# A change to a kernel

A Trainium2 kernel in Tile. Each change is traced through the code before it is run; then its result is given, and at the end why.

## The inputs

From the reference program:

~~~python
D_MODEL = 1024
BATCH = 1
SEQ = 512
DEPTH = 2
GRID_W = 64
CTX_LEN = 256
HEAD_DIM = 64
MIX_WIDTH = D_MODEL
NA_WIDTH = MIX_WIDTH // 4
NA_HEADS = NA_WIDTH // HEAD_DIM
NA_WIN_ROWS = 8
NA_WIN_COLS = 16
SSD_WIDTH = MIX_WIDTH // 2
SSD_HEADDIM = 64
SSD_HEADS = SSD_WIDTH // SSD_HEADDIM
SSD_GROUPS = 2
SSD_HEADS_PER_GROUP = SSD_HEADS // SSD_GROUPS
SSD_STATE = 128
SSD_CONV = 5
SSD_CHUNK = 128
SSD_CONV_CH = SSD_WIDTH + 2 * SSD_GROUPS * SSD_STATE
GQA_WIDTH = MIX_WIDTH - NA_WIDTH - SSD_WIDTH
GQA_Q_HEADS = GQA_WIDTH // HEAD_DIM
GQA_KV_HEADS = GQA_Q_HEADS // 2
GQA_REP = GQA_Q_HEADS // GQA_KV_HEADS
Q_BLOCK = 128
ROPE_THETA = 10000.0
ROPE_PAIRS = HEAD_DIM // 4
NA_IN = 3 * NA_WIDTH
SSD_IN = SSD_WIDTH + SSD_CONV_CH + 2 * SSD_HEADS
GQA_IN = GQA_WIDTH + 2 * GQA_KV_HEADS * HEAD_DIM
IN_WIDTH = NA_IN + SSD_IN + GQA_IN
FFN_HIDDEN = -(-(8 * D_MODEL) // (3 * 256)) * 256
EPS = 1e-6
kernel_name = 'hybrid_na_ssd_gqa_dit_block'
def setup_inputs(seed: int = 0) -> dict:
    key = jax.random.key(seed)
    ks = jax.random.split(key, 26)
    f32 = jnp.float32
    L = DEPTH
    def nrm(k, shape, scale):
        return jax.random.normal(k, shape, f32) * scale
    dt0 = jnp.exp(jax.random.uniform(ks[12], (L, 2, SSD_HEADS), f32, math.log(1e-3), math.log(1e-1)))
    return {
        'x': nrm(ks[0], (BATCH, SEQ, D_MODEL), 1.0),
        'c': nrm(ks[1], (BATCH, D_MODEL), 1.0),
        'ctx': nrm(ks[2], (BATCH, CTX_LEN, D_MODEL), 1.0),
        'c_ctx': nrm(ks[3], (D_MODEL,), 1.0),
        'mod_w': nrm(ks[4], (L, D_MODEL, 6 * D_MODEL), 0.5 * D_MODEL ** -0.5),
        'mod_b': nrm(ks[5], (L, 6 * D_MODEL), 0.01),
        'norm_attn_w': 1.0 + nrm(ks[6], (L, D_MODEL), 0.05),
        'norm_ffn_w': 1.0 + nrm(ks[7], (L, D_MODEL), 0.05),
        'w_in': nrm(ks[8], (L, D_MODEL, IN_WIDTH), D_MODEL ** -0.5),
        'na_rpb': nrm(ks[9], (L, NA_HEADS, 2 * NA_WIN_ROWS - 1, 2 * NA_WIN_COLS - 1), 0.1),
        'ssd_conv_w': nrm(ks[10], (L, SSD_CONV, SSD_CONV_CH), SSD_CONV ** -0.5),
        'ssd_conv_b': nrm(ks[11], (L, SSD_CONV_CH), 0.01),
        'ssd_dt_bias': dt0 + jnp.log(-jnp.expm1(-dt0)),
        'ssd_a_log': jnp.log(jax.random.uniform(ks[13], (L, 2, SSD_HEADS), f32, 1.0, 16.0)),
        'ssd_d': 1.0 + nrm(ks[14], (L, SSD_HEADS), 0.05),
        'ssd_norm_w': 1.0 + nrm(ks[15], (L, SSD_WIDTH), 0.05),
        'q_norm_w': 1.0 + nrm(ks[16], (L, HEAD_DIM), 0.05),
        'k_norm_w': 1.0 + nrm(ks[17], (L, HEAD_DIM), 0.05),
        'w_out': nrm(ks[18], (L, MIX_WIDTH, D_MODEL), MIX_WIDTH ** -0.5),
        'ffn_w_gate': nrm(ks[19], (L, D_MODEL, FFN_HIDDEN), D_MODEL ** -0.5),
        'ffn_w_up': nrm(ks[20], (L, D_MODEL, FFN_HIDDEN), D_MODEL ** -0.5),
        'ffn_w_down': nrm(ks[21], (L, FFN_HIDDEN, D_MODEL), FFN_HIDDEN ** -0.5),
        'final_norm_w': 1.0 + nrm(ks[22], (D_MODEL,), 0.05),
    }
def setup_inputs(seed=0):
    import zlib
    import numpy as np
    out = dict(_drawn_inputs(seed))
    spreads = {}
    factors = {'mod_b': 3.386,
     'na_rpb': 35.344,
     'ssd_conv_b': 8.0,
     'ssd_d': 5.556,
     'ssd_norm_w': 3.674,
     'q_norm_w': 8.0,
     'k_norm_w': 8.0,
     'norm_ffn_w': 2.699}
    for name, (base, spread) in spreads.items():
        noise = np.random.default_rng([zlib.crc32(name.encode()), seed]).standard_normal(out[name].shape)
        drawn = base * np.exp(spread * noise) if base else spread * noise
        out[name] = __import__('jax').numpy.asarray(drawn.astype(out[name].dtype))
    for name, factor in factors.items():
        out[name] = (out[name] * factor).astype(out[name].dtype)
    return out
~~~

## The kernel

This version passes the check below. Parts that the changes do not touch are left out, as marked.

~~~python
import math
from contextlib import ExitStack
import concourse.bass as bass
import concourse.tile as tile
from concourse import mybir
from concourse._compat import with_exitstack
F32 = mybir.dt.float32
F32R = mybir.dt.float32r
AF = mybir.ActivationFunctionType
ALU = mybir.AluOpType
AX = mybir.AxisListType
P = 128
D = 1024
KB = 8
NX = 512
NC = 256
NT = NX + NC
NHID = 22
EPS = 1e-6
L = 2
@with_exitstack
def hybrid_kernel(ctx: ExitStack, tc: tile.TileContext, a, out, dbg=None):
    nc = tc.nc
    dbg = dbg or {}
    cst = ctx.enter_context(tc.tile_pool(name="cst", bufs=1))
    sb = ctx.enter_context(tc.tile_pool(name="sb", bufs=1))
    ps = ctx.enter_context(tc.tile_pool(name="ps", bufs=1, space=bass.MemoryType.PSUM))
    dr = ctx.enter_context(tc.tile_pool(name="dr", bufs=1, space=bass.MemoryType.DRAM))
    uid = [0]
    def nm(s):
        uid[0] += 1
        return f"{s}_{uid[0]}"
    def T(pool, tag, bufs, shape, dt=F32):
        return pool.tile(shape, dt, tag=tag, bufs=bufs, name=nm(tag))
    XT = ["KA", "KA", "KB", "KB", "QN", "QN", "PHA", "PHB"]
    HT = ["HY"] * 4 + ["HS"] * 4 + ["HZ"] * 4 + ["PHA"] * 2 + ["PHB"] * 2
    GT = ["GV"] * 2 + ["GX"] * 4 + ["GB"] * 2 + ["GT"] * 2 + ["GC"] * 2 + ["GK", "GR", "GR", "GR"]
    BUFS = {t: (XT + HT + GT).count(t) for t in XT + HT + GT}
    BUFS.update(XFB=2, YO=1, HD=1)
    def slot(tag, dt=F32, shape=(P, NT)):
        return T(sb, tag, BUFS[tag], list(shape), dt)
    def ma(shape=(P, 776), dt=F32):
        return T(sb, "MA", 2, list(shape), dt)
    def mb(shape=(P, 776), dt=F32):
        return T(sb, "MB", 2, list(shape), dt)
    def mc(shape, dt=F32):
        return T(sb, "MC", 1, list(shape), dt)
    def sa(shape=(P, 256), dt=F32):
        return T(sb, "SA", 2, list(shape), dt)
    def sb_(shape=(P, 256), dt=F32):
        return T(sb, "SB", 2, list(shape), dt)
    def tiny(n):
        if n <= 16:
            return T(sb, "tiny", 14, [P, n])
        return T(sb, "tiny36", 5, [P, n]) if n <= 36 else T(sb, "tiny96", 4, [P, n])
    turn = [0]
    def ps_s(i=None):
        if i is None:
            i = turn[0] = 1 - turn[0]
        return T(ps, f"S{i}", 1, [P, 1024])
    def ps_t():
        return T(ps, "PT", 2, [P, 512])
    def ps_sm():
        return T(ps, "sm", 2, [P, 512])
    class Split:
        def __init__(self):
            self.t = [ps_t(), None]
        def __getitem__(self, idx):
            c0, c1 = idx[1].start, idx[1].stop
            if c0 < 512:
                return self.t[0][:, c0:c1]
            if self.t[1] is None:
                self.t[1] = ps_sm()
            return self.t[1][:, c0 - 512 : c1 - 512]
    WB = {"wr": 2, "wh": 3, "wl": 3}
    V = nc.vector
    S = nc.scalar
    G = nc.gpsimd
    PE = nc.tensor
    POW = G
    c0 = cst.tile([P, 146], F32, name="c0", tag="c0")
    nc.sync.dma_start(c0, a["cpk0"])
    ident = c0[:, 0:P]
    cv = c0[:, P : P + 16]
    sel = c0[:, P + 16 : P + 18]
    ones = cst.tile([P, P], F32, name="ones", tag="ones")
    V.memset(ones, 1.0)
    mhalf = cst.tile([P, 64], F32, name="mhalf", tag="mhalf")
    V.memset(mhalf, -0.5)
    def load_consts():
        ncol = a["cpk1"].shape[1]
        c1 = cst.tile([P, ncol], F32, name="c1", tag="c1")
        nc.scalar.dma_start(c1, a["cpk1"])
        nrow = a["crow"].shape[1]
        c2 = cst.tile([P, nrow], F32, name="c2", tag="c2")
        nc.scalar.dma_start(c2, a["crow"].to_broadcast([P, nrow]))
        pos = [0, 0]
        def take(i, n):
            t = (c1, c2)[i][:, pos[i] : pos[i] + n]
            pos[i] += n
            return t
        r = {}
        for k in ("mod_b", "naw", "nfw", "convw", "convb", "ssdnw"):
            n = {"mod_b": 48, "naw": 8, "nfw": 8, "convw": 40, "convb": 8, "ssdnw": 4}[k]
            r[k] = [take(0, n) for _ in range(L)]
        r["masks"] = take(0, 4 * P)
        r["nam"] = take(0, 144)
        r["cosT"] = take(0, 256)
        r["sinT"] = take(0, 256)
        for k, n in (("dtb", 16), ("alog", 16), ("dsk", 8), ("qnw", 64), ("knw", 64)):
            r[k] = [take(1, n) for _ in range(L)]
        for l in range(L):
            V.tensor_scalar_mul(r["convw"][l], r["convw"][l], 0.5)
            V.tensor_scalar_mul(r["convb"][l], r["convb"][l], 0.5)
            V.tensor_scalar_mul(r["qnw"][l], r["qnw"][l], 0.125)
            S.activation(r["alog"][l], r["alog"][l], AF.Exp)
            V.tensor_scalar_mul(r["alog"][l], r["alog"][l], -1.0)
        return r
    cs = cst.tile([P, KB, 32], F32, name="cs", tag="cs")
    V.memset(cs, 0.0)
    sg0 = tiny(16)
    S.activation(sg0, cv, AF.Silu)
    V.tensor_copy(cs[:, :, 0:2], sg0.rearrange("p (k v) -> p k v", v=2))
    modT = [[None] * 12 for _ in range(L)]
    wtag = [0]
    def mod_loads(l, c, tags):
        w, k = [], 0
        for tag in tags:
            if tag in WB:
                wt, n = T(sb, tag, WB[tag], [P, 2, 512]), 2
            else:
                wt, n = T(sb, tag, BUFS[tag], [P, 1, 512]), 1
            src = a["mod_w"][l, k * P : (k + n) * P, c * 512 : (c + 1) * 512]
            nc.sync.dma_start(wt, src.rearrange("(k p) n -> p k n", p=P))
            w += [wt[:, i, :] for i in range(n)]
            k += n
        return w
    def mod_chunk(l, c, w=None):
        pm = ps_s()
        cc = T(sb, "cc", 1, [P, KB, 32])
        G.tensor_copy(out=cc, in_=cs)
        if w is None:
            w = mod_loads(l, c, [("wr", "wh", "wl")[(wtag[0] + i) % 3] for i in range(4)])
            wtag[0] += 4
        for k in range(KB):
            j = k % 4
            PE.matmul(
                pm[32 * j : 32 * j + 32, 0:512], lhsT=cc[:, k, :], rhs=w[k],
                start=(k < 4), stop=(k >= 4), tile_position=(0, 32 * j),
            )
        pt = pm[:, 512:520]
        for hf in range(2):
            ms = T(sb, "QF", 2, [P, 256])
            V.tensor_copy(ms, pm[:, hf * 256 : hf * 256 + 256])
            for s in range(2):
                o = 4 * hf + 2 * s
                PE.matmul(pt[:, o : o + 2], lhsT=ms[:, s * P : (s + 1) * P], rhs=sel, start=True, stop=True)
        m = cst.tile([P, 4, 2], F32, name=f"mod{l}_{c}", tag=f"mod{l}_{c}")
        V.tensor_tensor(
            m, pt.rearrange("p (s v) -> p s v", v=2),
            mod_b[l][:, 4 * c : 4 * c + 4].unsqueeze(2).to_broadcast([P, 4, 2]), ALU.add,
        )
        modT[l][c] = m
    def mod_ap(l, which, d, v):
        return modT[l][which * 2 + d // 4][:, d % 4, v : v + 1]
    def scale_tiles(l, which, nw):
        res = []
        for i in range(2):
            c = which * 2 + i
            t = cst.tile([P, 4, 2], F32, name=f"sc{l}_{c}", tag=f"sc{l}_{c}")
            V.scalar_tensor_tensor(
                t, modT[l][c], 1.0, nw[:, 4 * i : 4 * i + 4].unsqueeze(2).to_broadcast([P, 4, 2]),
                ALU.add, ALU.mult,
            )
            res.append(t)
        return res
    def rsqrt_small(ssq, n, inv):
        v = tiny(n)
        V.tensor_scalar(out=v, in0=ssq, scalar1=inv, scalar2=EPS, op0=ALU.mult, op1=ALU.add)
        return rsqrt(v, n)
    def rsqrt(v, n):
        y = tiny(n)
        POW.tensor_tensor(out=y, in0=v, in1=mhalf[:, 0:n], op=ALU.pow)
        t = tiny(n)
        V.scalar_tensor_tensor(t, y, -0.5, y, ALU.mult, ALU.mult)
        V.tensor_tensor(t, t, v, ALU.mult)
        r = tiny(n)
        V.scalar_tensor_tensor(r, t, 1.5, y, ALU.add, ALU.mult)
        return r
    def parts(ntok):
        return [(0, 0, NX)] + ([(1, NX, NT)] if ntok > NX else [])
    def split(hi, lo, src, scale=None):
        if scale is None:
            S.activation(hi, src, AF.Copy)
            V.tensor_tensor(lo, src, hi.bitcast(F32), ALU.subtract)
        else:
            S.activation(hi, src, AF.Copy, scale=scale)
            V.scalar_tensor_tensor(lo, src, scale, hi.bitcast(F32), ALU.mult, ALU.subtract)
    def h_tiles():
        return [slot(HT[d], F32R) for d in range(KB)], [slot(HT[8 + d], F32R) for d in range(KB)]
    def spread(rstd, n):
        pb = ps_sm()
        for tb in range(n // P):
            PE.matmul(
                pb[:, tb * P : (tb + 1) * P], lhsT=rstd[:, tb : tb + 1].to_broadcast([P, P]),
                rhs=ident, start=True, stop=True,
            )
        pbs = T(sb, "pr", 3, [P, NX])[:, 0:n]
        S.activation(pbs, pb[:, 0:n], AF.Copy)
        return pbs
    def make_h(l, xT, h, pbs, part, shi, sc):
        v, c0, c1 = part
        n = c1 - c0
        for d in range(KB):
            aside = d in (2, 4, 6)
            t1 = (mb if aside else ma)([P, NX])[:, 0:n]
# ... lines 217 to 226 left out
    def load_w(src, n):
        raw = T(sb, "wr", 2, [P, n])
        nc.sync.dma_start(raw, src)
        hi = T(sb, "wh", 3, [P, n], F32R)
        lo = T(sb, "wl", 3, [P, n], F32R)
        S.activation(hi, raw, AF.Copy)
        V.tensor_tensor(lo, raw, hi.bitcast(F32), ALU.subtract)
        return hi, lo
    def proj_ws(pt, wh, wl, xh, xl, nk, segs, ks=None):
        order = ks or list(range(nk))
        for k in order:
            w0 = wh[:, k * P : (k + 1) * P]
            w1 = wl[:, k * P : (k + 1) * P]
            for i, (w, xx) in enumerate(((w0, xh[k]), (w0, xl[k]), (w1, xh[k]))):
                for c0, c1 in segs:
                    PE.matmul(
                        pt[:, c0:c1], lhsT=w, rhs=xx[:, c0:c1],
                        start=(k == (0 if len(order) == 1 else order[0]) and i == 0),
                        stop=(k == (nk - 1 if len(order) == 1 else order[-1]) and i == 2),
                    )
    def proj_as(pt, ws, n, kper, xh, xl, t):
        for k in range(KB):
            wh, wl = ws[k // kper]
            o = (k % kper) * n
            h0, l0 = (z[k][:, t * P : (t + 1) * P] for z in (xh, xl))
            for i, (s, w) in enumerate(((h0, wh), (h0, wl), (l0, wh))):
                PE.matmul(
                    pt[:, 0:n], lhsT=s, rhs=w[:, o : o + n],
                    start=(k == 0 and i == 0), stop=(k == KB - 1 and i == 2),
                )
    def load_half(dst, src, r0, half, n):
        nc.sync.dma_start(dst[64 * half : 64 * half + 64, 0:n].bitcast(F32), src[r0 : r0 + 64, 0:n])
    def prep_q(src, r0, n):
        Q = slot("QN", F32R)
        for i in range(2):
            load_half(Q, src[i], r0, i, n)
        return Q
    def prep_k(src, r0):
        r = []
        for i in range(2):
            K = slot("KA" if i == 0 else "KB", F32R)
            for hf in range(2):
                load_half(K, src[i], r0, hf, NT)
            r.append(K)
        return r
    def attn(qk, V2, xk, kts, qcols, t2s, ydst, side=False):
        nkt = len(kts)
        nk = nkt * P
        nq = len(qcols) * P
        ng = (nkt + 2) // 3
        yt = sb_()
        for qi, q0 in enumerate(qcols):
            ph = [slot("PH" + "AB"[j], F32, (P, 6, P)) for j in range(2)]
            for j in range(2):
                Q, K1, K2 = qk[j]
                st = ps_s(1 if t2s is not None or side else j)
                o0 = 512 - (xk[1] - xk[0]) if xk else 512
                for i, K in enumerate((K1, K2)):
                    if xk:
                        PE.matmul(
                            st[:, o0:512], lhsT=Q[:, q0 : q0 + P], rhs=K[:, xk[0] : xk[1]],
                            start=(i == 0), stop=(i == 1),
                        )
                    PE.matmul(st[:, 512:768], lhsT=Q[:, q0 : q0 + P], rhs=K[:, 512:768], start=(i == 0), stop=(i == 1))
                m = tiny(8)
                if t2s is not None:
                    V.tensor_tensor_reduce(
                        out=st[:, o0:512], in0=st[:, o0:512], in1=t2s[j][qi], scale=1.0, scalar=-3.0e38,
                        op0=ALU.add, op1=ALU.max, accum_out=m[:, 0:1],
                    )
                    V.tensor_reduce(out=m[:, 1:2], in_=st[:, 512:768], op=ALU.max, axis=AX.X)
                    V.tensor_scalar(
                        out=m[:, 2:3], in0=m[:, 0:1], scalar1=m[:, 1:2], scalar2=-1.0, op0=ALU.max, op1=ALU.mult
                    )
                else:
                    V.tensor_reduce(out=m[:, 0:1], in_=st[:, o0:768], op=ALU.max, axis=AX.X)
                    V.tensor_scalar_mul(m[:, 2:3], m[:, 0:1], -1.0)
                pr = T(sb, "pr", 3, [P, nk])
                S.activation(pr, st[:, o0:768], AF.Exp, bias=m[:, 2:3], accum_out=m[:, 3:4])
                V.reciprocal(m[:, 4:5], m[:, 3:4])
                G.tensor_scalar(out=pr, in0=pr, scalar1=m[:, 4:5], scalar2=1.0, op0=ALU.mult, op1=ALU.mult)
                for i in range(ng):
                    n = min(3, nkt - 3 * i)
                    pt = ps_t()
                    for k in range(n):
                        kk = 3 * i + k
                        PE.transpose(pt[:, k * P : (k + 1) * P], pr[:, kk * P : (kk + 1) * P], ident)
                    ptv = pt[:, 0 : n * P].rearrange("p (k q) -> p k q", q=P)
                    dst = ph[j][:, 3 * i : 3 * i + n, :]
                    if i % 2 == 0:
                        S.activation(dst, ptv, AF.Copy)
                    else:
                        V.tensor_copy(dst, ptv)
            pv = ps_sm()
            for k in range(nkt):
                for j in range(2):
                    PE.matmul(
                        pv[64 * j : 64 * j + 64, 0:P], lhsT=V2(kts[k], j), rhs=ph[j][:, k, :],
                        start=(k == 0), stop=(k == nkt - 1), tile_position=(0, 64 * j),
                    )
            qs = slice(qi * P, (qi + 1) * P)
            if len(ydst.shape) == 3:
                yv = yt[:, 0:nq].rearrange("p (r c) -> p c r", r=8)[:, 16 * qi : 16 * qi + 16, :]
                S.activation(yv, pv[:, 0:P].rearrange("p (c r) -> p c r", r=8), AF.Copy)
            else:
                S.activation(yt[:, qs], pv[:, 0:P], AF.Copy)
        yv = yt[:, 0:nq]
        if len(ydst.shape) == 3:
            yv = yv.rearrange("p (r c) -> p r c", r=8)
        nc.sync.dma_start(ydst, yv)
    xT = [slot(t) for t in XT]
    ssq0 = tiny(12)
    def load_tok(tb):
        src = a["x"][tb * P : (tb + 1) * P, :] if tb < 4 else a["ctx"][(tb - 4) * P : (tb - 3) * P, :]
        for hf in range(2):
            pt = (ps_t if hf == 0 else ps_sm)()
            xin = (ma if hf == 0 else mb)([P, 512])
            nc.sync.dma_start(xin, src[:, hf * 512 : hf * 512 + 512])
            for i in range(4):
                PE.transpose(pt[:, i * P : (i + 1) * P], xin[:, i * P : (i + 1) * P], ident)
            S.activation(xin, xin, AF.Square, accum_out=ssq0[:, 6 * hf + tb : 6 * hf + tb + 1])
            for i in range(4):
                d = 4 * hf + i
                if d % 2 == 0:
                    S.activation(xT[d][:, tb * P : (tb + 1) * P], pt[:, i * P : (i + 1) * P], AF.Copy)
                else:
                    V.tensor_copy(xT[d][:, tb * P : (tb + 1) * P], pt[:, i * P : (i + 1) * P])
    for tb in range(4):
        load_tok(tb)
    mw = [mod_loads(0, 0, GT[0:8]), mod_loads(0, 2, GT[8:16])]
    C = load_consts()
    mod_b, naw, nfw = C["mod_b"], C["naw"], C["nfw"]
    convb, ssdnw = C["convb"], C["ssdnw"]
    convw = [t.rearrange("p (b j) -> p b j", j=5) for t in C["convw"]]
    dtb, alog, dsk, qnw, knw = (C[k] for k in ("dtb", "alog", "dsk", "qnw", "knw"))
    mU, mL, mSL, mSU = (C["masks"][:, i * P : (i + 1) * P] for i in range(4))
    nam = C["nam"].rearrange("p (i c) -> p i c", i=3)
    cosT = C["cosT"].rearrange("p (t c) -> p t c", t=4)
    sinT = C["sinT"].rearrange("p (t c) -> p t c", t=4)
    mod_chunk(0, 0, mw[0])
    mod_chunk(0, 2, mw[1])
    for tb in range(4, 6):
        load_tok(tb)
    mw = [mod_loads(0, 1, ["wh", "wl", "XFB", "XFB", "YO", "HD"]), mod_loads(0, 3, HT[4:8] + HT[12:16])]
    ssq1 = tiny(6)
    rstd = []
    for c0, c1 in ((0, 4), (4, 6)):
        V.tensor_tensor(ssq1[:, c0:c1], ssq0[:, c0:c1], ssq0[:, 6 + c0 : 6 + c1], ALU.add)
        rstd.append(spread(rsqrt_small(ssq1[:, c0:c1], c1 - c0, 1.0 / D), (c1 - c0) * P))
    mod_chunk(0, 1, mw[0])
    mod_chunk(0, 3, mw[1])
    def interleave(*gens):
        total = max(n for n, _ in gens)
        pos = [0] * len(gens)
        for i in range(total):
            for k, (n, g_) in enumerate(gens):
                while pos[k] < n and pos[k] * total <= i * n:
                    next(g_, None)
                    pos[k] += 1
        for n, g_ in gens:
            for _ in g_:
                pass
    for l in range(L):
        last = l == L - 1
        ntok = NX if last else NT
        xsegs = [(0, NX)]
        asegs = [(0, NX), (NX, NT)]
        osegs = xsegs if last else asegs
        ntt = ntok // P
        xcp = [(0, 0, NX), (1, NX, NT)]
        tparts = [(0, 0, 256), (0, 256, NX)] if last else xcp
        sc1 = scale_tiles(l, 1, naw[l])
        hh, hl = h_tiles()
        for r_, part in zip(rstd, xcp):
            make_h(l, xT, (hh, hl), r_, part, 0, sc1)
        xsp = []
        def wblk(i):
            return load_w(a["w_blk"][l, i].rearrange("p k c -> p (k c)"), 1024)
        def spill(pt, n, name, scale, perm):
            if perm:
                hi, lo = ma([P, NT], F32R), mb([P, NT], F32R)
            else:
                hi, lo = (T(sb, "pr", 3, [P, NT], F32R) for _ in range(2))
            if perm:
                pr_ = [(0, 512)] + ([(512, n)] if n > 512 else [])
            else:
                pr_ = [(0, n)]
            for c0, c1 in pr_:
                sv, hv, lv = pt[:, c0:c1], hi[:, c0:c1], lo[:, c0:c1]
                if perm and c0 == 0:
                    sv = sv.rearrange("p (r c) -> p c r", c=64)
                    hv, lv = (z.rearrange("p (c r) -> p c r", r=8) for z in (hv, lv))
                if scale == 1.0:
                    split(hv, lv, sv)
                else:
                    split(hv, lv, sv, scale)
            r = []
            for t in (hi, lo):
                d = dr.tile([P, NT], F32, name=nm(name), tag=nm(name))
                nc.sync.dma_start(d[:, 0:n], t[:, 0:n].bitcast(F32))
                r.append(d)
            return r
        ws = [wblk(i) for i in range(2)]
        pts = [ps_s(), Split()]
        for seg in osegs:
            for k in range(KB):
                for w, pt in zip(ws, pts):
                    proj_ws(pt, w[0], w[1], hh, hl, KB, [seg], [k])
        for d in range(KB):
            t = dr.tile([P, NT], F32, name=nm("xsp"), tag=f"xsp{l}_{d}")
            nc.sync.dma_start(t[:, 0:ntok], xT[d][:, 0:ntok])
            xsp.append(t)
        nqk = [spill(pts[i], ntok, "nq", 0.125, True) for i in range(2)]
        for i in range(2, 4):
            w = wblk(i)
            pt = ps_s()
            proj_ws(pt, w[0], w[1], hh, hl, KB, asegs)
            nqk.append(spill(pt, NT, "nk", 1.0, True))
        Vn = []
        for b in range(2):
            w = wblk(4 + b)
            pt = ps_s()
            proj_ws(pt, w[0], w[1], hh, hl, KB, asegs)
            t = mb([P, NT])
            S.activation(
                t[:, 0:512].rearrange("p (c r) -> p c r", r=8), pt[:, 0:512].rearrange("p (r c) -> p c r", c=64),
                AF.Copy,
            )
            S.activation(t[:, 512:768], pt[:, 512:768], AF.Copy)
            vt = slot("GV", F32, (P, 6, P))
            for i in range(2):
                pt = ps_t()
                for k in range(3):
                    PE.transpose(pt[:, k * P : (k + 1) * P], t[:, (3 * i + k) * P : (3 * i + k + 1) * P], ident)
                V.tensor_copy(vt[:, 3 * i : 3 * i + 3, :], pt[:, 0:384].rearrange("p (t c) -> p t c", c=P))
            Vn.append(vt)
        ydr = [dr.tile([P, NT], F32, name=nm("ydr"), tag=nm("ydr")) for _ in range(4)]
        nhalf = 2 if last else 3
        def na_bias(h, half):
            t2 = slot("GR", F32, (P, 2, 48, 8))
            rp = a["rpb"][l, h]
            for i in range(2):
                r0 = 32 - 16 * (half + i)
                nc.sync.dma_start(t2[:, i], rp[:, r0 : r0 + 48, :])
            G.tensor_tensor(
                out=t2, in0=t2, in1=nam[:, half : half + 2].unsqueeze(3).to_broadcast([P, 2, 48, 8]), op=ALU.add
            )
            return [t2[:, i].rearrange("p c r -> p (c r)") for i in range(2)]
        def na():
            for b in range(2):
                qk = []
                for j in range(2):
                    Q = prep_q(nqk[b], 64 * j, ntok)
                    qk.append((Q, *prep_k(nqk[2 + b], 64 * j)))
                def vsel(kt, j):
                    return Vn[b][:, kt, 64 * j : 64 * j + 64]
                for half in range(nhalf):
                    if half < 2:
                        yv = ydr[b][:, 0:512].rearrange("p (r c) -> p r c", c=64)
                        attn(
                            qk, vsel, (128 * half, 128 * half + 384), [half, half + 1, half + 2, 4, 5],
                            [256 * half, 256 * half + 128], [na_bias(2 * b + j, half) for j in range(2)],
                            yv[:, :, 32 * half : 32 * half + 32],
                        )
                    else:
                        attn(qk, vsel, None, [4, 5], [512, 640], None, ydr[b][:, 512:768], True)
                    yield
        Vg = slot("GK", F32, (P, 6, P))
        dtr = T(sb, "dtr", 1, [P, 6, 16])
        raws = [slot("GR", F32, (P, 6, P)) for _ in range(3)]
        ssr = tiny(36)
# ... lines 498 to 500 left out
        def head_in(pt, i, t):
            S.activation(raws[i][:, t, :], pt, AF.Copy)
            sq = sa([P, P])
            S.activation(sq, pt, AF.Square)
            o = 12 * i + 2 * t
            V.tensor_reduce(
                out=ssr[:, o : o + 2], in_=sq.rearrange("p (h c) -> p h c", c=64), op=ALU.add, axis=AX.X
            )
        def head_out(i, wvec, r, n):
# ... lines 510 to 513 left out
            for t in range(nt):
                w3 = wvec.unsqueeze(1).to_broadcast([P, 2, 64])
                rv = raw[:, t, :].rearrange("p (h c) -> p h c", c=64)
                G.tensor_tensor(out=rv, in0=rv, in1=w3, op=ALU.mult)
            c = T(sb, "pr", 3, [P, 4, P])
            s = T(sb, "pr", 3, [P, 4, P])
            for t in range(4):
                rv = raw[:, t, :]
# ... lines 522 to 544 left out
        def p_kv():
            wkv = []
            for i in range(3):
                k0, k1 = 3 * i, min(3 * i + 3, 8)
                wkv.append(load_w(a["w_kvdt"][l, :, k0:k1, :].rearrange("p k c -> p (k c)"), (k1 - k0) * 272))
            for t in range(6):
                pt = ps_sm() if t % 2 else ps_t()
                proj_as(pt, wkv, 272, 3, hh, hl, t)
                V.tensor_copy(Vg[:, t, :], pt[:, 128:256])
                V.tensor_tensor(dtr[:, t, :], pt[:, 256:272], dtb[l], ALU.add)
                head_in(pt[:, 0:P], 0, t)
        def p_q():
            wq = [load_w(a["w_q"][l, i].rearrange("p k c -> p (k c)"), 1024) for i in range(2)]
            for t in range(ntt):
                pt = ps_sm() if t % 2 else ps_t()
                proj_as(pt, wq, 256, 4, hh, hl, t)
                for i in range(2):
                    head_in(pt[:, i * P : (i + 1) * P], 1 + i, t)
# ... lines 563 to 566 left out
                def vsel(kt, j):
                    return Vg[:, kt, 64 * g : 64 * g + 64]
                for half in range(nhalf):
                    if half < 2:
                        attn(
                            qk, vsel, (0, 512), list(range(6)), [256 * half, 256 * half + 128], None,
                            ydr[2 + g][:, 256 * half : 256 * half + 256],
                        )
                    else:
                        attn(qk, vsel, None, [4, 5], [512, 640], None, ydr[2 + g][:, 512:768])
                    yield
        xs = [[slot("GX", F32, (P, 3, 256)) for _ in range(2)] for _ in range(2)]
        Bs, BT, CT = [None] * 2, [None] * 2, [None] * 2
        def p_xbc(b):
            conly = last and b >= 6
            w = wblk(6 + b)
            pt = ps_s(0 if b >= 3 else None)
            proj_ws(pt, w[0], w[1], hh, hl, KB, xsegs if conly else asegs)
            cp = ma()
            wid = 512 if conly else 770
            G.memset(cp[:, 0:2], 0.0)
            G.memset(cp[:, 514:516], 0.0)
            S.activation(cp[:, 2:514], pt[:, 0:512], AF.Copy)
            if not conly:
                G.memset(cp[:, 772:774], 0.0)
                S.activation(cp[:, 516:772], pt[:, 512:768], AF.Copy)
            ac = mb()
            S.activation(
                ac[:, 0:wid], cp[:, 0:wid], AF.Identity, scale=convw[l][:, b, 0:1], bias=convb[l][:, b : b + 1]
            )
            for j in range(1, 5):
                V.scalar_tensor_tensor(
                    ac[:, 0:wid], cp[:, j : j + wid], convw[l][:, b, j : j + 1], ac[:, 0:wid], ALU.mult, ALU.add
                )
            th = cp
            S.activation(th[:, 0:wid], ac[:, 0:wid], AF.Tanh)
            o = ac if b < 4 else slot("GT" if b < 6 else "GC")
            V.scalar_tensor_tensor(o[:, 0:512], th[:, 0:512], 1.0, ac[:, 0:512], ALU.add, ALU.mult)
            if not conly:
                V.scalar_tensor_tensor(o[:, 512:768], th[:, 514:770], 1.0, ac[:, 514:770], ALU.add, ALU.mult)
            if b < 6:
                if b >= 4:
                    Bs[b - 4] = slot("GB", F32, (P, 6, P))
                    BT[b - 4] = o
                for i in range(2):
                    pt = ps_t()
                    for k in range(3):
                        t = 3 * i + k
                        PE.transpose(pt[:, k * P : (k + 1) * P], o[:, t * P : (t + 1) * P], ident)
                    src = pt[:, 0:384].rearrange("p (t c) -> p t c", c=P)
                    if b < 4:
                        dst = xs[b // 2][i][:, :, (b % 2) * P : (b % 2) * P + P]
                    else:
                        dst = Bs[b - 4][:, 3 * i : 3 * i + 3, :]
                    S.activation(dst, src, AF.Copy)
            else:
                CT[b - 6] = o
        zsp = [dr.tile([P, 6, 256], F32, name=nm("zsp"), tag=nm("zsp")) for _ in range(2)]
        def p_z(g):
            wz = [load_w(a["w_z"][l, g, i].rearrange("p k c -> p (k c)"), 1024) for i in range(2)]
            for t in range(ntt):
                pt = ps_sm() if t % 2 else ps_t()
                proj_as(pt, wz, 256, 4, hh, hl, t)
                th = sa()
                S.activation(th, pt[:, 0:256], AF.Tanh, scale=0.5)
                V.scalar_tensor_tensor(th, th, 1.0, pt[:, 0:256], ALU.add, ALU.mult)
                nc.sync.dma_start(zsp[g][:, t, :], th)
        p_kv()
        p_q()
        r = rsqrt_small(ssr, 36, 1.0 / 64)
        for b in range(3):
            p_xbc(b)
            head_out(b, qnw[l] if b else knw[l], r, ntok if b else NT)
        def rest():
            for b in range(3, 8):
                p_xbc(b)
                yield
            for g in range(2):
                p_z(g)
                yield
        interleave((2 * nhalf, na()), (7, rest()))
        dtv = T(sb, "dtv", 1, [P, 6, 16])
        dA = T(sb, "dA", 1, [P, 6, 16])
        fl = lambda t: t.rearrange("p c h -> p (c h)")
        tmp = tiny(96)
        e1 = tiny(96)
        s1 = tiny(96)
        s2 = tiny(96)
        V.tensor_scalar_mul(tmp, fl(dtr), -1.0)
        V.tensor_tensor(tmp, fl(dtr), tmp, ALU.min)
        S.activation(e1, tmp, AF.Exp)
        V.tensor_scalar_add(tmp, e1, 2.0)
        V.reciprocal(s1, tmp)
        V.tensor_tensor(s1, s1, e1, ALU.mult)
        V.tensor_tensor(s2, s1, s1, ALU.mult)
        V.tensor_scalar(out=tmp, in0=s2, scalar1=2.0 / 17, scalar2=2.0 / 15, op0=ALU.mult, op1=ALU.add)
        for kk in (13, 11, 9, 7, 5, 3, 1):
            V.tensor_tensor(tmp, tmp, s2, ALU.mult)
            V.tensor_scalar_add(tmp, tmp, 2.0 / kk)
        V.tensor_tensor(tmp, tmp, s1, ALU.mult)
        V.scalar_tensor_tensor(fl(dtv), fl(dtr), 0.0, tmp, ALU.max, ALU.add)
        V.tensor_tensor(dA, dtv, alog[l].unsqueeze(1).to_broadcast([P, 6, 16]), ALU.mult)
        pd = ps_sm()
        for i, m in enumerate((mU, mL, mSL, mSU, ones)):
            PE.matmul(pd[:, i * 96 : (i + 1) * 96], lhsT=m, rhs=fl(dA), start=True, stop=True)
        EX = T(sb, "EX", 1, [P, 5, 6, 16])
        S.activation(EX.rearrange("p a c h -> p (a c h)"), pd[:, 0:480], AF.Exp)
        tdt = T(sb, "tdt", 1, [P, 6, 16])
        V.tensor_tensor(tdt[:, :, 0:8], dtv[:, :, 0:8], EX[:, 2, :, 0:8], ALU.mult)
        V.tensor_tensor(tdt[:, :, 8:16], dtv[:, :, 8:16], EX[:, 3, :, 8:16], ALU.mult)
        def hb(ap, w):
            return ap.unsqueeze(2).to_broadcast([P, ap.shape[1], w])
        ych = list(range(ntt))
        y = [[slot(t).rearrange("p (t c) -> p t c", c=256) for t in tt] for tt in (("HY", "HY"), ("HY", "HY"))]
        def ysl(g, c):
            return y[g][c // 3][:, c % 3, :]
        def xsl(g, c):
            return xs[g][c // 3][:, c % 3, :].rearrange("p (h q) -> p h q", q=64)
        def diag(c, g):
            h0 = 4 * g
            ua = ma([P, 4, P])
            la = mb([P, 4, P])
            G.tensor_tensor(
                out=ua, in0=mU.unsqueeze(1).to_broadcast([P, 4, P]), in1=hb(dA[:, c, h0 : h0 + 4], P), op=ALU.mult
            )
            V.tensor_tensor(la, mL.unsqueeze(1).to_broadcast([P, 4, P]), hb(dA[:, c, 8 + h0 : 12 + h0], P), ALU.mult)
            pd = ps_sm()
            PE.matmul(pd, lhsT=mSL, rhs=ua, start=True, stop=False)
            PE.matmul(pd, lhsT=mSU, rhs=la, start=False, stop=True)
            pg = pd[:, 0:P]
            cs_ = slice(c * P, (c + 1) * P)
            E = ua
# ... lines 699 to 706 left out
            V.tensor_tensor(E, E, gu.unsqueeze(1).to_broadcast([P, 4, P]), ALU.mult)
            xfb = T(sb, "XFB", 2, [P, 2, 4, 64])
            G.tensor_tensor(out=xfb[:, 0], in0=xsl(g, c), in1=hb(dtv[:, c, h0 : h0 + 4], 64), op=ALU.mult)
            V.tensor_tensor(xfb[:, 1], xsl(g, c), hb(dtv[:, c, 8 + h0 : 12 + h0], 64), ALU.mult)
            py = pd[:, 256:512]
            for h in range(4):
                o = py[:, h * 64 : h * 64 + 64]
                PE.matmul(o, lhsT=E[:, h, :], rhs=xfb[:, 0, h, :], start=True, stop=False)
                PE.matmul(o, lhsT=Wb[:, h, :], rhs=xfb[:, 1, h, :], start=False, stop=True)
            ydst = ysl(g, c)
            G.tensor_tensor(
                out=ydst.rearrange("p (h q) -> p h q", q=64), in0=xsl(g, c), in1=hb(dsk[l][:, h0 : h0 + 4], 64), op=ALU.mult
            )
            V.tensor_tensor(ydst, py, ydst, ALU.add)
        fo = [4, 5, 0, 1, 2, 3]
        bo = [5, 4, 3, 2, 1, 0]
        hst = [None]
        def step(i):
            hs = hst[0]
            nhs = [slot("HS")[:, 0:512] for _ in range(2)] if i < 5 else None
            for dd, order in enumerate((fo, bo)):
                c = order[i]
                if i > 0 and c in ych:
                    py = ps_t()
                    for g in range(2):
# ... lines 732 to 734 left out
                        )
                    yo = T(sb, "YO", 1, [P, 8, 64])
                    V.tensor_tensor(
                        yo, py.rearrange("p (h q) -> p h q", q=64), hb(EX[:, dd, c, 8 * dd : 8 * dd + 8], 64), ALU.mult
# ... lines 739 to 742 left out
                if i < 5:
# ... lines 744 to 757 left out
                    else:
                        hd = T(sb, "HD", 1, [P, 8, 64])
                        V.tensor_tensor(
                            hd, hs[dd].rearrange("p (h q) -> p h q", q=64),
# ... lines 762 to 767 left out
        def load_z():
            for g in range(2):
                for i in range((ntt + 2) // 3):
                    n = min(3, ntt - 3 * i)
                    t = slot("HZ").rearrange("p (t c) -> p t c", c=256)
                    nc.sync.dma_start(t[:, 0:n, :], zsp[g][:, 3 * i : 3 * i + n, :])
                    zt.append(t)
        YT = ["GX"] * 4 + ["GB"] * 2 + ["GT"] * 2 + ["GV"] * 2 + ["GC"] * 2 + ["GK", "GR", "GR", "GR"]
# ... lines 776 to 790 left out
        def y_out(b):
            pt = ps_s()
            for t in range(ntt):
                PE.transpose(pt[:, t * P : (t + 1) * P], ysl(b // 2, t)[:, (b % 2) * P : (b % 2) * P + P], ident)
            k = 2 + b
            yh[k], yl[k] = (slot(t, F32R) for t in YT[2 * b : 2 * b + 2])
            split(yh[k][:, 0:ntok], yl[k][:, 0:ntok], pt[:, 0:ntok], ssdnw[l][:, b : b + 1])
        def y_in(b):
            src = ma([P, NT]) if b % 2 else mb([P, NT])
            nc.sync.dma_start(src[:, 0:ntok], ydr[b][:, 0:ntok])
            k = b if b < 2 else b + 4
            yh[k], yl[k] = (slot(t, F32R) for t in YT[8 + 2 * b : 10 + 2 * b])
            split(yh[k][:, 0:ntok], yl[k][:, 0:ntok], src[:, 0:ntok])
        def ssd():
            load_z()
            if not last:
                for c in (4, 5):
                    for g in range(2):
                        diag(c, g)
                        yield
            for i in range(6):
                step(i)
                yield
                if i == 1 and not last:
                    gate(4, 5)
                    yield
# ... lines 817 to 825 left out
        def extra():
            todo = [(1, c) for c in range(4, 12)] if last else [(0, c) for c in range(4, 12)] + [(1, c) for c in range(4)]
            for z in todo:
                mod_chunk(*z)
                yield
# ... lines 831 to 835 left out
        xT = [slot(t) for t in XT]
        for d in range(KB):
            nc.sync.dma_start(xT[d][:, 0:ntok], xsp[d][:, 0:ntok])
        acc = None
        korder = [2, 3, 4, 5, 0, 1, 6, 7]
        def residual(d, pt, which, prts, sqacc):
            nonlocal acc
            for v, c0, c1 in prts:
                V.scalar_tensor_tensor(
                    xT[d][:, c0:c1], pt[:, c0:c1], mod_ap(l, which, d, v), xT[d][:, c0:c1], ALU.mult, ALU.add
                )
            if not sqacc:
                return None
            c0, c1 = prts[0][1], prts[-1][2]
# ... lines 850 to 854 left out
            S.activation(sq, xT[d][:, c0:c1], AF.Square)
            if 0 < d < KB - 1:
                V.tensor_tensor(acc[:, c0:c1], acc[:, c0:c1], sq, ALU.add)
            return sq
        def token_sums(src, n):
            pq = ps_sm()
            for tb in range(n):
                PE.matmul(
                    pq[:, tb : tb + 1], lhsT=src[:, tb * P : (tb + 1) * P], rhs=ones[:, 0:1], start=True, stop=True
                )
            return pq[:, 0:n]
        fin = False
        def tail_blocks(load, nk, xh, xl, which, order, then):
            d0, d1 = KB - 2, KB - 1
            ws = [load(d) for d in (d0, d1)]
            pts = [ps_s() for _ in ws]
# ... lines 871 to 888 left out
        def load_wo(d):
            return load_w(a["w_out"][l, d].rearrange("p k c -> p (k c)"), 1024)
        for d in range(KB - 2):
            w = load_wo(d)
            pt = ps_s()
            proj_ws(pt, w[0], w[1], yh, yl, KB, osegs, korder)
            residual(d, pt, 2, parts(ntok), True)
        sc2 = scale_tiles(l, 4, nfw[l])
        hs2 = []
        def norm2(part, r_):
            if not hs2:
                hs2.extend(h_tiles())
            make_h(l, xT, hs2, r_, part, 3, sc2)
        tail_blocks(load_wo, KB, yh, yl, 2, korder, norm2)
        hh, hl = hs2
        def load_gu(name, j):
            return load_w(a[name][l, j].rearrange("p k c -> p (k c)"), 1024)
        def final(part, r_):
            if part[1] == 0:
                for i in range(2):
                    fw.append(slot(HT[i])[:, 0:512])
                    nc.scalar.dma_start(fw[i], a["fnw"][:, i * 512 : i * 512 + 512].to_broadcast([P, 512]))
            for t in range(part[1] // P, part[2] // P):
                tt = t - part[1] // P
                for i in range(2):
# ... lines 914 to 917 left out
                    V.scalar_tensor_tensor(o, pt, r_[:, tt : tt + 1], fw[i], ALU.mult, ALU.mult)
                    nc.sync.dma_start(out[t * P : (t + 1) * P, i * 512 : i * 512 + 512], o)
        fw = []
        j0 = 0
        groups = [8, 7, 7]
        for gi, ng in enumerate(groups):
            gh, gl_ = [], []
            for j in range(j0, j0 + ng):
                if j == 0:
                    ws = [load_gu(n, 0) for n in ("w_gate", "w_up")]
                    pg, pu = ps_s(), Split()
                    for part in tparts:
                        for k in range(KB):
                            for w, pt in zip(ws, (pg, pu)):
                                proj_ws(pt, w[0], w[1], hh, hl, KB, [part[1:]], [k])
                else:
                    w = load_gu("w_gate", j)
                    pg = ps_s()
                    proj_ws(pg, w[0], w[1], hh, hl, KB, osegs)
                sg = ma([P, NT])
                S.activation(sg[:, 0:ntok], pg[:, 0:ntok], AF.Silu)
                if j > 0:
                    w = load_gu("w_up", j)
                    pu = ps_s()
                    proj_ws(pu, w[0], w[1], hh, hl, KB, osegs)
                gg = mb([P, NT])
                for c0, c1 in osegs if j == 0 else [(0, ntok)]:
# ... lines 945 to 951 left out
            def load_dn(d):
                return load_w(a["w_down"][l, d, :, j0 : j0 + ng, :].rearrange("p k c -> p (k c)"), ng * P)
            for d in range(KB - 2 if fin else KB):
                w = load_dn(d)
                pt = ps_s()
# ... lines 957 to 976 left out
    def act(w):
        n = w.shape[-1]
        return w.reshape(2, 2, 4, 128, n).transpose(0, 1, 3, 2, 4)
# ... lines 980 to 1024 left out
def kernel(**inputs):
# ... lines 1026 to 1030 left out
    for k, v in arrs.items():
        arrays[f"in_{k}_dram"] = v
        aps[k] = nc.dram_tensor(f"in_{k}_dram", v.shape, mybir.dt.from_np(v.dtype), kind="ExternalInput").ap()
    o = nc.dram_tensor("out_0_dram", (512, 1024), F32, kind="ExternalOutput").ap()
# ... lines 1035 to 1039 left out
~~~

## The check

Each version is built for the chip and then run in the instruction-level simulator with its race detector on. The run must end, and the outputs must be finite and agree with the reference within bounds. A version can fail by a data race, a semaphore race, a deadlock, NaN or inf, wrong values, a read of memory that it has not written, or a refusal by the build. The simulator fills memory that was never written with NaN and refuses most reads of bytes that still belong to an earlier tile. Tile gives a tile its slot at its first write; tiles of one tag take their slots in the order in which the code first writes them, while other ready work may be reordered; a deadlock over slots is found when the kernel is built. The race detector takes semaphore waits and drains, with what follows from them, as order. Queue order serves between TensorE's matmuls and transposes, except in the row-tile case below; on another engine it does not order a compute instruction's write after an earlier compute instruction's read, whatever the distance. It also counts as data races, when nothing orders them, two engines on one PSUM bank and 32-partition quadrant, reads included; two matmuls from different row tiles of one tiling mode into one bank and quadrant; and two Pool instructions in which different Q7 cores both read or both write the same 16 partitions, the cores being counted from each operand's start partition. A wait on an engine's compute instruction covers its earlier compute instructions. Most reads of SBUF or PSUM bytes last written under another tensor's name are refused, padding included.

## Change 1, to the kernel above

~~~diff
--- before.py
+++ after.py
@@ -33,7 +33,7 @@
     def T(pool, tag, bufs, shape, dt=F32):
         return pool.tile(shape, dt, tag=tag, bufs=bufs, name=nm(tag))
     XT = ["KA", "KA", "KB", "KB", "QN", "QN", "PHA", "PHB"]
-    HT = ["HY"] * 4 + ["HS"] * 4 + ["HZ"] * 4 + ["PHA"] * 2 + ["PHB"] * 2
+    HT = ["HY"] * 4 + ["HS"] * 4 + ["HZ"] * 4 + ["PHA", "PHB", "HC", "QN"]
     GT = ["GV"] * 2 + ["GX"] * 4 + ["GB"] * 2 + ["GT"] * 2 + ["GC"] * 2 + ["GK", "GR", "GR", "GR"]
     BUFS = {t: (XT + HT + GT).count(t) for t in XT + HT + GT}
     BUFS.update(XFB=2, YO=1, HD=1)
@@ -123,13 +123,15 @@
     V.tensor_copy(cs[:, :, 0:2], sg0.rearrange("p (k v) -> p k v", v=2))
     modT = [[None] * 12 for _ in range(L)]
     wtag = [0]
-    def mod_loads(l, c, tags):
+    def mod_loads(l, c, tags, after=None):
         w, k = [], 0
         for tag in tags:
             if tag in WB:
                 wt, n = T(sb, tag, WB[tag], [P, 2, 512]), 2
             else:
                 wt, n = T(sb, tag, BUFS[tag], [P, 1, 512]), 1
+            if after is not None:
+                G.tensor_copy(out=wt[:, :, 0:1], in_=after[:, 0:n, 0:1])
             src = a["mod_w"][l, k * P : (k + n) * P, c * 512 : (c + 1) * 512]
             nc.sync.dma_start(wt, src.rearrange("(k p) n -> p k n", p=P))
             w += [wt[:, i, :] for i in range(n)]
@@ -137,10 +139,10 @@
         return w
     def mod_chunk(l, c, w=None):
         pm = ps_s()
-        cc = T(sb, "cc", 1, [P, KB, 32])
+        cc = T(sb, "HC" if w is None else "MC", 1, [P, KB, 32])
         G.tensor_copy(out=cc, in_=cs)
         if w is None:
-            w = mod_loads(l, c, [("wr", "wh", "wl")[(wtag[0] + i) % 3] for i in range(4)])
+            w = mod_loads(l, c, [("wr", "wh", "wl")[(wtag[0] + i) % 3] for i in range(4)], cc)
             wtag[0] += 4
         for k in range(KB):
             j = k % 4
@@ -333,7 +335,7 @@
         yv = yt[:, 0:nq]
         if len(ydst.shape) == 3:
             yv = yv.rearrange("p (r c) -> p r c", r=8)
-        nc.sync.dma_start(ydst, yv)
+        nc.scalar.dma_start(ydst, yv)
     xT = [slot(t) for t in XT]
     ssq0 = tiny(12)
     def load_tok(tb):
@@ -423,7 +425,7 @@
             r = []
             for t in (hi, lo):
                 d = dr.tile([P, NT], F32, name=nm(name), tag=nm(name))
-                nc.sync.dma_start(d[:, 0:n], t[:, 0:n].bitcast(F32))
+                nc.scalar.dma_start(d[:, 0:n], t[:, 0:n].bitcast(F32))
                 r.append(d)
             return r
         ws = [wblk(i) for i in range(2)]
@@ -630,7 +632,7 @@
                 th = sa()
                 S.activation(th, pt[:, 0:256], AF.Tanh, scale=0.5)
                 V.scalar_tensor_tensor(th, th, 1.0, pt[:, 0:256], ALU.add, ALU.mult)
-                nc.sync.dma_start(zsp[g][:, t, :], th)
+                nc.scalar.dma_start(zsp[g][:, t, :], th)
         p_kv()
         p_q()
         r = rsqrt_small(ssr, 36, 1.0 / 64)
~~~

### Trace

1. Hunks, in order.
 (a) `HT` ends `["PHA", "PHB", "HC", "QN"]` instead of two PHA and two PHB. This alters the pool tags and `BUFS`.
 (b) `mod_loads` gains `after`. A Pool `tensor_copy` writes `wt[:, :, 0:1]` before the DMA.
 (c) `cc` moves from tag `cc` to `HC` (no `w` given) or `MC` (`w` given), and `cc` is passed as `after`.
 (d) The `attn` output store moves from the sync queue to the scalar queue.
 (e) The `spill` stores move likewise.
 (f) The `p_z` store to `zsp` moves likewise.

2. Counts for (a). `BUFS` counts XT + HT + GT.
 - Before: PHA 1+2 = 3, PHB 3, QN 2, no HC.
 - After: PHA 1+1 = 2, PHB 2, QN 2+1 = 3, HC 1.
 - A `slot` is 768 x 4 = 3072 bytes, so two slots leave and two come in, a net of 0.
 - The `cc` tag's 8 x 32 x 4 = 1024 bytes go away. `MC` could grow by at most 1024 bytes if its other tiles were smaller.
 The total does not rise, so space is closed.

3. Is there a slot for every simultaneous holder at the start? `xT` holds QN twice, PHA once and PHB once, first written in `load_tok(0)`. `mod_loads(0, 3, HT[4:8] + HT[12:16])` now takes HS x4, PHA, PHB, HC and QN, which are eight tiles with n = 1, so k runs 0..7. Against the holders this makes PHA 2 of 2, PHB 2 of 2, QN 3 of 3 and HC 1 of 1. It fits. `mod_chunk(0, 3, mw[1])` reads them and frees them before `h_tiles()` of layer 0 first writes hl[4..7] in the same four tags.

4. Layer 0 attention: can `na()` starve? hl[4], hl[5] and hl[7] hold one PHA, one PHB and one QN until the last `p_z`. `xT` is last read by the `xsp` stores, which come before `na()`, so two QN, one PHA and one PHB become free.
 - Each b takes two Q tiles from `prep_q`, which is exactly two QN slots. The tiles of b=1 wait only for reads made by b=0.
 - `attn` takes one PHA and one PHB per qi. The next qi waits for the `pv` matmuls of the one before.
 - The old lists left the same: 3 - 2 = 1 PHA and 2 QN.
 No holder depends on a later tile here.

5. End of the layer. `xT = [slot(t) for t in XT]` takes two QN, one PHA and one PHB. `norm2` calls `h_tiles()` while that `xT` lives, giving PHA 1+1, PHB 1+1, QN 2+1 and HC 1. All fit exactly. Layer 1's `h_tiles()` needs the `hs2` tiles back, and their last readers are the gate and up projections, already past in program order. Layer 1 reaches the same state, and `fw` uses `HT[0]` and `HT[1]`, still HY. Lines left out might ask for PHA or PHB themselves (gqa, `residual`). Their demand is not visible, so nothing is claimed about them.

6. `HC` with one buffer is shared by hl[6] and the `cc` tiles. Could a `cc` be wanted while hl[6] is live and needed later? The order of first writes is:
 - the tile of `mod_loads(0, 3, ...)`;
 - hl[6] of layer 0;
 - twelve `cc` tiles from `extra` (8 + 4 entries in `todo`);
 - hl[6] of `hs2`;
 - hl[6] of layer 1;
 - eight `cc` tiles;
 - hl[6] of the last `hs2`.
 hl[6] of a layer is read by the `proj_ws` calls written before `na()` and by `p_kv`, `p_q`, `p_xbc` and `p_z`. All of these are written out before `extra` is even defined, since `interleave((2 * nhalf, na()), (7, rest()))` drains both generators. A `cc` therefore waits only on earlier work. The calls of `extra` are in left-out lines, but they can only follow its definition.

7. `cc` in `MC`. The four calls with `w` (chunks 0, 2, 1, 3) precede the layer loop. Each tile is released by the eight matmuls of its own chunk, and those need only `mw` loads already issued. The `mc` tiles of the layers come later, so one buffer suffices.

8. The new Pool copy. `tags` in this path are only wr, wh and wl, so `wt` is [P, 2, 512] and n = 2. `wt[:, :, 0:1]` is [P, 2, 1] and `after[:, 0:2, 0:1]` is [P, 2, 1], both F32 in SBUF, which Pool may access. The source was written by `G.tensor_copy(out=cc, in_=cs)` in full, under the same name, so nothing unwritten is read. Both Pool operands start at partition 0, so each Q7 core meets only its own 16 partitions.

9. Does the DMA overwrite the copied column in order, and wholly? The DMA destination is the whole `wt`, a write after a write on the same tile, so the DMA waits for the Pool copy. That copy, as first writer, waits for the earlier occupant of the slot. The DMA is thus behind the old readers through Pool's wait. The two stray columns are replaced by weights before `PE.matmul` reads `rhs=w[k]`. Values are unchanged.

10. Is the next `cc` write ordered after Pool's own reads of the old `cc`? Queue order on Pool does not serve for a write after a read. The next write waits for the old chunk's matmuls, which read `cc`. Matmuls k = 0, 2, 4 and 6 each wait for the DMA of one `wt`, and each such DMA waited for the Pool copy that read `cc`. All four copies are therefore behind the wait. The same chain covers hl[6] taking the slot after the last `cc`.

11. Slots of wr/wh/wl in `extra`. Chunk one uses wr, wh, wl, wr; chunk two wh, wl, wr, wh; chunk three wl, wr, wh, wl. At most two of a tag fall in one chunk, with 2, 3 and 3 buffers. Pool stalls only until the previous users finish: earlier matmuls, or the splits in `load_w`. None of those needs a later Pool instruction, so no cycle forms.

12. Stores on the scalar queue. For `ydst`, `yt` is written by ACT. The DMA needs a wait on the ACT write, or an explicit drain, even from ACT's own queue. Both ends are tiles (`yt`, `ydr`), whose dependencies yield that wait. `lo` in `spill` and `th` in `p_z` are last written by Vector, so ACT's queue stalls on Vector there. Vector's inputs are earlier TensorE and ACT results, so the stall ends. Readers `load_half`, `y_in` and `load_z` on sync depend on the DRAM tiles `d`, `ydr` and `zsp`, so a completion wait crosses the queues. The reuse of SA, SB, MA, MB and pr slots waits for the DMA's read.

13. Legality of those DMAs. They are plain F32 copies with no cast (`bitcast(F32)` stays) and no transpose. The DMA page places plain copies issued from SP and from ACT alike on hardware descriptor generation. The access patterns are unaltered, so the descriptor count is too: for the 8 x 32 piece, 128 x 8 runs over 16 engines, far below 65,535.

14. Weighing. No fault was met on the printed lines. The riskiest new access is Pool's read of `cc` and its write into `wt` ahead of the DMA; it is closed by `nc.sync.dma_start(wt, ...)` covering the whole tile and by the matmuls that wait on it. The residual doubt is slot demand for PHA, PHB and MC in left-out lines, where a deadlock would be the likely failure. The forecast is a pass.

Verdict before the run: it passes the check (chance of passing: 86 in 100).

### Result

The version passed the check.

## Why change 1 passed

A near version deadlocked:

~~~text
DeadlockException: Deadlock detected!
Tile HC_87_380 (needed by I-381, InstTensorCopy from kernel.py::143) is waiting for a slot of tag 'HC' of pool 'sb' (bufs=1); all of that tag's slots are held by HC_71_342.
Tile wr_175_788 (needed by I-789, InstDMACopy from kernel.py::231) is waiting for a slot of tag 'wr' of pool 'sb' (bufs=2); all of that tag's slots are held by wr_155_658, wr_165_723.
Tile wh_156_660 (needed by I-662, InstActivation from kernel.py::234) is waiting for a slot of tag 'wh' of pool 'sb' (bufs=3); all of that tag's slots are held by wh_127_513, wh_130_519, wh_59_318.
[cut]
~~~

From that version to this one:

~~~diff
--- before.py
+++ after.py
@@ -140,5 +140,5 @@
     def mod_chunk(l, c, w=None):
         pm = ps_s()
-        cc = T(sb, "HC", 1, [P, KB, 32])
+        cc = T(sb, "HC" if w is None else "MC", 1, [P, KB, 32])
         G.tensor_copy(out=cc, in_=cs)
         if w is None:
~~~

The tightest place is the new one-buffer tag `HC`, in the opening weight loads.

`mod_loads(0, 3, HT[4:8] + HT[12:16])` now first writes an `HC` tile. Its readers are the matmuls of `mod_chunk(0, 3, mw[1])`. Between the two stands `mod_chunk(0, 1, mw[0])`, which first writes its own `cc`. That order is safe only because `"HC" if w is None else "MC"` sends `cc` to `MC` whenever weights are preloaded. The `MC` tile of chunk 1 is freed by that chunk's matmuls, and chunk 3 follows.

In the near version `cc` was always `HC`. The message has `HC_87_380`, needed by a `TensorCopy`, waiting for the slot held by `HC_71_342`. Counting `nm` calls, tile 71 is the `HC` weight tile of chunk 3 (the `QN` tile is 72), and 87 is the `cc` of chunk 1, right after its `ps_s` tile 86. The holder is released only by chunk 3, whose own `cc` needs the same slot after 87, so the wait never ends. The blocked `wr` and `wh` tiles likely follow from this.

The rule, from the task's check and the message: first writes of one tag keep code order, and a slot frees only after its tile's last access. After startup, every `HC` tile's readers precede the next first write in the printed lines.

The trace in hindsight. The forecast was right. Steps 6 and 7 together decided it: step 6 lists the first writes of `HC` with the chunk 3 weight tile before hl[6], and step 7 places the four startup `cc` tiles in `MC`. Neither says that those tiles in `HC` would lock. Step 5, the `MC` claims in steps 2 and 7 and the call sites in step 6 rested on left-out lines; step 11 asserted that no earlier user needs a later Pool instruction. The pass settles, for the build and simulator, the doubts about slot demand for PHA, PHB and `MC`. Behaviour on the chip was not run.

To carry over. When a scratch tile moves to a one-buffer tag shared with preloaded weights, list that tag's first writes in code order and check that each holder's last reader comes before the next first write, including a chunk loaded ahead and used after another chunk.
